# A change to a kernel

A Trainium2 kernel in raw Bass. Each change is traced through the code before it is run; then its result is given, and at the end why.

## The inputs

From the reference program:

~~~python
D_MODEL = 1024
BATCH = 1
SEQ = 1024
DEPTH = 2
DEC_BATCH = 8
DEC_SEQ = 16
PAST_LEN = 256
CHUNK = 64
HEAD_DIM = 64
D_MIX = D_MODEL
D_CONV = D_MIX // 4
CONV_WIDTH = 3
D_ATTN = D_MIX // 2
ATTN_HEADS = D_ATTN // HEAD_DIM
KV_HEADS = 2
GQA_GROUP = ATTN_HEADS // KV_HEADS
D_KV = KV_HEADS * HEAD_DIM
WINDOW = 128
WIN_CHUNKS = WINDOW // CHUNK
ROPE_DIM = HEAD_DIM // 4
ROPE_THETA = 500000.0
D_GMLP = D_MIX // 4
GMLP_HEADS = D_GMLP // HEAD_DIM
GMLP_CHUNK = 128
D_FF = 4 * D_MODEL
D_IN_PROJ = 3 * D_CONV + D_ATTN + 2 * D_KV + 2 * D_GMLP
EPS = 1e-6
kernel_name = "hymba_style_streaming_conv_swa_gmlp"
_drawn_inputs = setup_inputs
def setup_inputs(seed: int = 0) -> dict:
    key = jax.random.key(seed)
    ks = jax.random.split(key, 20)
    f32 = jnp.float32
    def nrm(k, shape, s):
        return jax.random.normal(k, shape, f32) * s
    w_buf = min(WINDOW, PAST_LEN)
    return {
        "x_prompt": nrm(ks[0], (BATCH, SEQ, D_MODEL), 1.0),
        "x_sample": nrm(ks[1], (DEC_BATCH, DEC_SEQ, D_MODEL), 1.0),
        "cache_conv": nrm(ks[2], (DEPTH, DEC_BATCH, CONV_WIDTH - 1, D_CONV), 1.0),
        "cache_k": nrm(ks[3], (DEPTH, DEC_BATCH, w_buf, KV_HEADS, HEAD_DIM), 1.0),
        "cache_v": nrm(ks[4], (DEPTH, DEC_BATCH, w_buf, KV_HEADS, HEAD_DIM), 1.0),
        "w_norm1": 1.0 + nrm(ks[5], (DEPTH, D_MODEL), 0.02),
        "w_in": nrm(ks[6], (DEPTH, D_MODEL, D_IN_PROJ), D_MODEL ** -0.5),
        "w_conv": nrm(ks[7], (DEPTH, CONV_WIDTH, D_CONV), CONV_WIDTH ** -0.5),
        "attn_sinks": nrm(ks[8], (DEPTH, ATTN_HEADS), 1.0),
        "gmlp_ln_g": 1.0 + nrm(ks[9], (DEPTH, D_GMLP), 0.02),
        "gmlp_ln_b": nrm(ks[10], (DEPTH, D_GMLP), 0.02),
        "w_spatial": nrm(ks[11], (DEPTH, GMLP_HEADS, GMLP_CHUNK, GMLP_CHUNK), GMLP_CHUNK ** -0.5),
        "b_spatial": 1.0 + nrm(ks[12], (DEPTH, GMLP_HEADS, GMLP_CHUNK), 0.1),
        "w_group_norm": 1.0 + nrm(ks[13], (DEPTH, D_MIX), 0.02),
        "w_out": nrm(ks[14], (DEPTH, D_MIX, D_MODEL), D_MIX ** -0.5),
        "w_norm2": 1.0 + nrm(ks[15], (DEPTH, D_MODEL), 0.02),
        "w_ff1": nrm(ks[16], (DEPTH, D_MODEL, D_FF), D_MODEL ** -0.5),
        "w_ff2": nrm(ks[17], (DEPTH, D_FF, D_MODEL), D_FF ** -0.5),
        "w_norm_final": 1.0 + nrm(ks[18], (D_MODEL,), 0.02),
    }
def setup_inputs(seed=0):
    import zlib
    import numpy as np
    out = dict(_drawn_inputs(seed))
    spreads = {}
    factors = {'attn_sinks': 6.944,
     'gmlp_ln_g': 21.339,
     'gmlp_ln_b': 20.396,
     'w_group_norm': 2.885,
     'w_norm2': 2.678,
     'w_norm_final': 24.488}
    for name, (base, spread) in spreads.items():
        noise = np.random.default_rng([zlib.crc32(name.encode()), seed]).standard_normal(out[name].shape)
        drawn = base * np.exp(spread * noise) if base else spread * noise
        out[name] = __import__('jax').numpy.asarray(drawn.astype(out[name].dtype))
    for name, factor in factors.items():
        out[name] = (out[name] * factor).astype(out[name].dtype)
    return out
~~~

## The kernel

This version passes the check below. Parts that the changes do not touch are left out, as marked.

~~~python
from contextlib import ExitStack
import numpy as np
import concourse.bass as bass
from concourse import mybir
F32 = mybir.dt.float32
F32R = mybir.dt.float32r
ALU = mybir.AluOpType
ACT = mybir.ActivationFunctionType
AX_X = mybir.AxisListType.X
P = 128
D = 1024
SEQ = 1024
# ... lines 13 to 24 left out
T = (SEQ + DEC_BATCH * DEC_SEQ) // P
TS = T - 1
ROWS = T * P
KD = D // P
# ... lines 29 to 33 left out
AHEAD = 3
# ... lines 35 to 62 left out
    def __init__(self, nc, ctx, name, plan, now, by=1, primed=None):
# ... lines 64 to 66 left out
        self.now, self.by, self.n, self.seen = now, by, 0, {}
# ... lines 68 to 70 left out
    def tick(self, key=None):
        if self.now["l"] == 0:
            self.n += self.by
            self.seen[key] = self.n
        return self.sem, self.by
# ... lines 76 to 81 left out
class Primed:
# ... lines 83 to 85 left out
    def count(self, n):
        return self.sem, n + 1
def program(nc, io, plan):
    (x_prompt, x_sample, cache_conv, cache_k, cache_v, w_norm1, w_in, w_conv, sinks, ln_g, ln_b, w_spatial,
# ... lines 90 to 92 left out
    with ExitStack() as ctx:
# ... lines 94 to 101 left out
        x = place("x", [P, T, D])
# ... lines 103 to 123 left out
        xn = place("xn", [P, 2, D])
        gN = place("gN", [P, D])
        S = place("S", [P, 2, HEADS * P], at=base_n)
# ... lines 127 to 170 left out
        squares = place("squares", [P, D], at=base_r)
        ident = place("ident", [P, P])
# ... lines 173 to 205 left out
        ps = ctx.enter_context(nc.psum_tensor("ps", [P, 8, 512], F32))
        ff_ops = nc.dram_tensor("ff_ops", [DEPTH, len(ROW_OPS), FB, P, 2, 512], F32).ap()
        ff_raw = nc.dram_tensor("ff_raw", [DEPTH, len(ROW_RAW), FB, P, 512], F32).ap()
        x_kept = nc.dram_tensor("x_kept", [DEPTH, T, P, D], F32).ap()
        ff_last = nc.dram_tensor("ff_last", [DEPTH, FB, P, 2, 2, P], F32).ap()
        now = {"l": 0}
# ... lines 212 to 246 left out
        pair_done, x_added, e_added = plain("pair_done"), plain("x_added"), plain("e_added")
        layer_in = sig("layer_in", 16)
        g1_in = sig("g1_in", 16)
# ... lines 250 to 255 left out
        norm_ss, norm_ms, norm_r, xn_ready = sig("norm_ss"), sig("norm_ms"), sig("norm_r"), sig("xn_ready", primed=primed)
# ... lines 257 to 293 left out
            return {"P1": first[:, 0:512], "P2": second[:, 0:512], "P4": second[:, 512:SEQ], "P5": s_one[:],
                    "P6": s_two[:], "P3": s_one[:], "P7": first[:, 512:SEQ]}
        def fop(b, i):
            return now["l"] * FOPS + len(FORD) * (b - CB) + i + 1
        def made(b, kind):
            return now["l"] * FOPS + len(FORD) * (b - CB) + (FORD if b == CB else PORD).index(kind) + 1
        def fslot(b, i):
            return (len(FORD) * (b - CB) + i + 4) % 8
        def fblock(b):
            return now["l"] * SB + b - CB
        def acc_count(b, name):
            return len(FACC) * fblock(b) + FACC[name]
        def row_number(b, k):
            return now["l"] * STORES + len(ROW_OPS) * b + k
        def ring_dmas(n):
            return 1 if kind_of(n) in ROW_RAW else 2
        def raw_rows_sent(b):
            return raw_sent[b % 2], 16 * len(ROW_RAW) * (now["l"] * (FB // 2) + b // 2 + 1)
        def ring_split(n, j):
            done = (n // len(ORDER)) * len(ROW_RAW) + ROW_RAW.index(kind_of(n))
            return HALF * (now["l"] * FGROUPS * len(ROW_RAW) + done) + j + 1
        s_rows = (s1[:], s2[:], s3[:], h_all[:, :, 0:4, HR:ROWS])
        s_full = tuple(view[:, 1] for view in (s1_full, s2_full, s3_full)) + (b_all[:, 1, 0:4, HR:ROWS],)
        def quarter(b, chunk, half):
            return q[:, (2 * b + chunk) % 4, half * HR:(half + 1) * HR].rearrange("p (g n) -> p g n", g=2)
        def product_banks(kind):
            return ps[:, FBANK[kind]:FBANK[kind] + 2, 0:HG]
        def ring_landed(n):
            each = sum(ring_dmas(m) for m in range(n % 4, STAGES, 4))
            return ring_in[n % 4], 16 * (now["l"] * each + sum(ring_dmas(m) for m in range(n % 4, n + 1, 4)))
        def pair_count(n, p):
            return now["l"] * PAIRS + HALF * n + p + 1
        def kind_of(n):
            return ORDER[n % len(ORDER)]
        def sum_count(grp, which, j):
            return now["l"] * SUMS + (grp * 4 + which) * HALF + j + 1
        def pair_bank(n, p):
            return (6, 7, 4, 5, 0, 1)[(HALF * n + p) % 6]
        def final_order(layers):
            return (0, 1, 2, 3, 8, 4, 5, 6, 7) if layers == DEPTH else tuple(range(T))
        def slot_free(i, l):
            j = i - 8
            return l * (j + 1 + U_END) if j < 0 else l * UNITS + j + 1
        def raw_landed(n):
            first = U_OUT + 8
            halves = len([u for u in range(first, min(n + 1, first + 8)) if u % RAW == n % RAW])
            return 16 * (now["l"] * (UNITS // RAW + 8 // RAW) + n // RAW + 1 + halves)
        def released(i):
            return w_used.count(now["l"] * UNITS + (i + 1))
        def first_splits(t):
            return {2: (0,), 3: (1,), 5: (2,), 7: (3,)}.get(t, ())
        def norm_banks(w, t):
            first = (0, 2)[t % 2] if w == 1 else (6, 4)[t % 2]
            return first, first + 1
        def ids_of_w1(b):
            return U_FF + 4 * b
        def load_x(engine, tiles):
            for t in tiles:
                src = x_prompt[0, tile(t), :] if t < TS else x_sample.rearrange("b s d -> (b s) d")
                engine.dma_start(x[:, t, :], src).then_inc(x_in[t], 16)
# ... lines 354 to 360 stand in the diff
            in_k = w_in.rearrange("l (k p) e -> (l k) p e", p=P)
            ff1_k = w_ff1.rearrange("l (k p) e -> (l k) p e", p=P)
            def load(dst, src, signal, key=None):
                sp.dma_start(dst, src, allow_slow_non_contiguous=True).then_inc(*signal.tick(key))
            def unit(n, shift, dst, src):
                l, s = now["l"], n % RAW
                if isinstance(shift, int) and n < RAW:
                    sp.wait_ge(*w_ready.count(l * (UNITS + n - RAW + 1)))
                else:
                    sp.wait_ge(*w_ready.count(l * UNITS + shift + (n - RAW + 1)))
                sp.dma_start(dst, src).then_inc(raw_in[s], 16)
            def rows_unit(n, shift, rows, r0, c0, cols):
                s = n % RAW
                unit(n, shift, raw[:, s, 0:cols], rows[bass.ds(r0, P), c0:c0 + cols])
            def cols_unit(n, shift, ks, k0, c0):
                s = n % RAW
                dst = raw[:, s, :].rearrange("p (k e) -> p k e", k=4)
                unit(n, shift, dst, ks[bass.ds(k0, 4), :, bass.ds(c0, P)].rearrange("k p e -> p k e"))
            def w1_units(n, shift, f0):
                for c in range(2):
                    for hk in range(2):
                        cols_unit(n + 2 * c + hk, shift, ff1_k, now["l"] * KD + 4 * hk, f0 + c * P)
            def store_ops(b, ks):
                for k in ks:
                    o = row_number(b, k)
                    sp.wait_ge(row_lo, row_count(b, k))
                    sp.dma_start(ff_ops[now["l"], k, b], row_op[:, o % 3].bitcast(F32)).then_inc(row_sent[o % 3], 16)
            def store_last(b):
                sp.wait_ge(last_lo, now["l"] * FB + b + 1)
                sp.dma_start(ff_last[now["l"], b], last_op[:].bitcast(F32)).then_inc(last_sent, 16)
            def store_raw(b):
                parts = row_parts(b)
                sp.wait_ge(q_done, now["l"] * CHUNKS + 2 * b + 2)
                for k, name in enumerate(ROW_RAW):
                    sp.dma_start(ff_raw[now["l"], k, b], parts[name]).then_inc(raw_sent[b % 2], 16)
            def store_rows(b):
                store_raw(b)
                store_ops(b, range(len(ROW_OPS)))
                store_last(b)
            def rows_stored(grp):
                stored = row_number(HALF * (grp + 1), 0)
                for n in range(3):
                    sp.wait_ge(row_sent[n], 16 * ((stored - n + 2) // 3))
                for b in (HALF * grp + HALF - 2, HALF * grp + HALF - 1):
                    sp.wait_ge(*raw_rows_sent(b))
                sp.wait_ge(last_sent, 16 * (now["l"] * FB + HALF * (grp + 1)))
            def load_w2(dst, name, grp, half, col):
                f0 = grp * HALF * 2 * P
                rows = w_ff2[now["l"], f0:f0 + HALF * 2 * P, col:col + 512].rearrange("(j h p) e -> h p j e", h=2, p=P)
                sp.dma_start(dst, rows[half]).then_inc(b_in[name], 16)
            def load_ring(n):
                grp = n // len(ORDER)
                if n >= 4:
                    sp.wait_ge(pair_done, pair_count(n - 4, HALF - 1))
                if kind_of(n) in ROW_RAW:
                    src = ff_raw[now["l"], ROW_RAW.index(kind_of(n)), grp * HALF:(grp + 1) * HALF]
                    sp.dma_start(ring[n % 4][:, :, 1, :].bitcast(F32), src.rearrange("j p n -> p j n")).then_inc(
                        ring_in[n % 4], 16)
                    return
                src = ff_ops[now["l"], ROW_OPS.index(kind_of(n)), grp * HALF:(grp + 1) * HALF]
                for h in range(2):
                    sp.dma_start(ring[n % 4][:, :, h, :].bitcast(F32),
                                 src[:, :, h, :].rearrange("j p n -> p j n")).then_inc(ring_in[n % 4], 16)
            def f_units(b):
                if b == CB:
                    sp.wait_ge(*w_ready.count((now["l"] + 1) * UNITS))
                else:
                    sp.wait_ge(f_lo, fop(b - 1, len(FORD) - 1))
                for j in range(4):
                    c, hk = divmod(j, 2)
                    k0, c0 = now["l"] * KD + 4 * hk, (2 * b + c) * P
                    sp.dma_start(raw[:, j, :].rearrange("p (k e) -> p k e", k=4),
                                 ff1_k[bass.ds(k0, 4), :, bass.ds(c0, P)].rearrange("k p e -> p k e")).then_inc(
                                     f_in[j], 16)
            def keep_x(t):
                sp.wait_ge(*out_acc.at(attn_index(1, t)))
                sp.dma_start(x_kept[now["l"], t], x[:, t, :]).then_inc(x_saved, 16)
            def bring_x(part):
                tiles = (slice(0, HALF), slice(HALF, T))[part]
                sp.dma_start(x[:, tiles, :], x_kept[now["l"], tiles].rearrange("t p d -> p t d")).then_inc(
                    x_back[part], 16)
            def load_last(grp):
                src = ff_last[now["l"], grp * HALF:(grp + 1) * HALF]
                sp.dma_start(ring_all[:, 0, 4:8, HR:HR + 512].bitcast(F32),
                             src.rearrange("j p h c n -> p j (h c n)")).then_inc(last_landed, 16)
            for l in range(DEPTH):
                now["l"] = l
                for cb in range(6):
                    if cb == 4:
                        sp.wait_ge(*norm_T.at((1, TS)))
                        sp.nop(nofuse=True)
                        load(ccin[:], cache_conv[l].rearrange("b j c -> (b j) c"), mid_in)
                        load(gG[:], w_group[bass.ds(l, 1), 768:1024].broadcast_to([P, 256]), mid_in)
                        load(wnat[:], w_spatial[l].rearrange("g i j -> i g j"), mid_in)
                        for b in range(DEC_BATCH):
                            load(kc[64 * (b % 2):64 * (b % 2) + 64, b // 2, :],
                                 cache_k[l, b, CHUNK:2 * CHUNK].rearrange("r h d -> r (h d)"), mid_in, "last")
# ... lines 458 to 463 stand in the diff
                def query_units(ks):
                    for k in ks:
                        rows_unit(U_Q + k, 0, in_rows, l * D + k * P, COL_Q, 512)
                in_units(U_KVU, COL_KVU, 512)
                for k in range(0, KD, 2):
                    n = U_VG + k // 2
                    unit(n, 0, raw[:, n % RAW, :].rearrange("p (k e) -> p k e", k=2),
                         in_k[l * KD + k:l * KD + k + 2, :, COL_VG:COL_VG + 256].rearrange("k p e -> p k e"))
                query_units(range(RAW))
                sp.wait_ge(*ws_done.at("act"))
                sp.nop(nofuse=True)
                sp.wait_ge(*ws_zero.at(None))
                sp.nop(nofuse=True)
                for b in range(DEC_BATCH):
                    load(wsS[16 * b:16 * b + 16, :, 16 * b:16 * b + 16], wsT[0:16, :, 0:16], diag_in, "last")
                query_units(range(RAW, KD))
                sp.wait_ge(*mixed_full.at(TS))
                sp.nop(nofuse=True)
                load(vs[0:64], cache_v[l, :, CHUNK:2 * CHUNK].rearrange("b r h d -> r b (h d)"),
                     vs_in)
                for b in range(DEC_BATCH):
                    load(vs[64:80, b, :], v_sb[16 * b:16 * b + 16, TS, :], vs_in, "last")
                for part in range(2):
                    for n in range(2):
                        for j in range(4):
                            i = U_OUT + 8 * part + 4 * n + j
                            cols = slice(n * 512, n * 512 + 512)
                            s = i % RAW
                            if part == 1:
                                r0 = l * D + 256 + HD * j
                                unit(i, 0, raw[0:HD, s, :], out_rows[bass.ds(r0, HD), cols])
                                sp.dma_start(raw[HD:P, s, :], out_rows[bass.ds(r0 + HD * G4, HD), cols]).then_inc(
                                    raw_in[s], 16)
                            else:
                                unit(i, 0, raw[:, s, :], out_rows[bass.ds(l * D + (0, 1, 6, 7)[j] * P, P), cols])
                w1_units(ids_of_w1(0), 0, 0)
                for t in range(T):
                    keep_x(t)
                for b in range(1, CB):
                    w1_units(ids_of_w1(b), 0, b * 2 * P)
                f_units(CB)
                store_rows(0)
                store_rows(1)
                f_units(CB + 1)
                store_rows(2)
                f_units(CB + 2)
                for b in range(CB + 1, FB - 1):
                    store_raw(b - 1)
                    store_ops(b - 1, range(4))
                    store_last(b - 1)
                    if b + 2 < FB:
                        f_units(b + 2)
                last = FB - 1
                sp.wait_ge(f_lo, fop(last, 6))
                load_w2(b11, "b11", 0, 0, 0)
                store_raw(last - 1)
                store_ops(last - 1, (0, 1))
                rows_stored(0)
                sp.wait_ge(f_used, fop(last, 2))
                load_ring(0)
                store_ops(last - 1, (2, 3))
# ... lines 525 to 557 left out
                if l + 1 < DEPTH:
# ... lines 559 to 561 left out
                    load(gN[:], w_norm1[bass.ds(l + 1, 1), :].broadcast_to([P, D]), g1_in)
# ... lines 563 to 568 left out
        def _(pool):
            for sem in primed:
                pool.nop(nofuse=True).then_inc(sem, 1)
            nc.gpsimd.memset(ident[:], 0.0).then_inc(ident_set, 1)
# ... lines 573 to 575 left out
            nc.gpsimd.affine_select(out=ident[:], in_=ident[:], compare_op=ALU.not_equal, fill=1.0, base=0,
# ... lines 577 to 581 left out
            def powers():
                for t in range(T):
                    pool.wait_ge(*norm_ss.at(t))
                    here()
                    nc.gpsimd.tensor_scalar(ms[:, t:t + 1], ss[:, t:t + 1], 1.0 / D, EPS, ALU.mult,
# ... lines 587 to 590 left out
            def next_powers(layers):
                for k, t in enumerate(final_order(layers)):
                    pool.wait_ge(next_ss, layers * T + k + 1)
                    here()
                    nc.gpsimd.tensor_scalar(ms[:, t:t + 1], ss[:, t:t + 1], 1.0 / D, EPS, ALU.mult,
# ... lines 596 to 601 left out
            for l in range(DEPTH):
# ... lines 603 to 615 left out
                load(lng[:], ln_g[bass.ds(l, 1), :].broadcast_to([P, 256]), layer_in)
                load(lnb[:], ln_b[bass.ds(l, 1), :].broadcast_to([P, 256]), layer_in)
                load(bsp[:, 0, :], b_spatial[l].rearrange("g p -> p g"), layer_in)
                load(sink[:, 0, :], sinks[bass.ds(l, 1), :].broadcast_to([P, HEADS]), layer_in)
                for b in range(DEC_BATCH):
                    load(bsp[16 * b:16 * b + 16, 1, :],
                         b_spatial[l, :, 0:16].rearrange("g p -> p g"), layer_in)
                    load(sink1[16 * b:16 * b + 16, :],
                         sinks[bass.ds(l, 1), b:b + 1].broadcast_to([16, 1]), layer_in, "last")
# ... lines 625 to 652 left out
                load(gN[:], w_norm2[bass.ds(l, 1), :].broadcast_to([P, D]), g2_in)
                powers()
                if l == DEPTH - 1:
                    pool.wait_ge(pair_done, pair_count(STAGES - 4, HALF - 1))
                    pool.dma_start(gN[:], w_final.rearrange("(a d) -> a d", a=1).broadcast_to([P, D])).then_inc(fin_in, 16)
# ... lines 658 to 661 left out
        def _(act):
            def split(ids, cols=512):
                for i in ids:
                    l, n = now["l"], i
                    act.wait_ge(raw_in[n % RAW], raw_landed(n))
                    act.wait_ge(*w_used.count(slot_free(i, l)))
# ... lines 668 to 676 left out
            def next_sum(layers, t):
                k = final_order(layers).index(t)
                if layers == 0:
                    act.wait_ge(x_in[t], 16)
                elif t < HALF:
                    act.wait_ge(x_added, (layers - 1) * PAIRS + HALF * (STAGES - 3) + t + 1)
                    act.wait_ge(pair_done, layers * PAIRS - 3 * HALF)
                elif t < TS:
                    act.wait_ge(x_added, (layers - 1) * PAIRS + HALF * (STAGES - 1) + t - HALF + 1)
                else:
                    act.wait_ge(e_added, layers * 2 * FGROUPS)
                if layers > 0 or k >= 1:
                    act.wait_ge(next_ss, layers * T + k)
                nc.scalar.activation(squares[:], x[:, t, :], ACT.Square,
                                     accum_out=ss[:, t:t + 1]).then_inc(next_ss, 1)
# ... lines 692 to 708 left out
            def square_part(c, g):
                act.wait_ge(*relu_done.count(now["l"] * 2 * CB * GROUPS + h_count(c, g)))
# ... lines 711 to 748 left out
                elif n == 0:
                    act.wait_ge(f_used, fop(FB - 1, 3))
                else:
                    act.wait_ge(f_used, fop(FB - 1, 6))
                w = {"P1": b11, "P2": b21, "P3": b22, "P4": b21, "P5": b11, "P6": b11, "P7": b12}[kind]
                for j in range(HALF):
                    if kind in ("P1", "P2", "P3"):
                        act.wait_ge(b_in[{"P1": "b11", "P2": "b21", "P3": "b22"}[kind]], 16 * (l * FGROUPS + grp + 1))
                    else:
                        act.wait_ge(t_made, sum_count(grp, ("P5", "P6", "P7", "P4").index(kind), j))
                    nc.scalar.activation(wh[:, HALF * half + j, :], w[:, j, :], ACT.Copy).then_inc(op_hi, 1)
            def z_high(grp, js):
                act.wait_ge(b_in["b12"], 16 * (now["l"] * FGROUPS + grp + 1))
                act.wait_ge(z_used, 2 * (now["l"] * FGROUPS + grp) + js[0] // 2)
                for j in js:
                    nc.scalar.activation(zh[j % 2], b12[:, j, :].rearrange("p (a n) -> p a n", a=KD),
                                         ACT.Copy).then_inc(z_hi_done, 1)
            def f_high(b, kind):
                i = FORD.index(kind)
                m = len(FORD) * (b - CB) + i
                if m < 4:
                    act.wait_ge(*released(ids_of_w1(1) + m))
                elif m < 8:
                    act.wait_ge(*released(ids_of_w1(2) + (0, 2, 1, 3)[m - 4]))
                else:
                    act.wait_ge(f_used, now["l"] * FOPS + m - 7)
                if kind in FSUM:
                    act.wait_ge(f_sum, len(FSUM) * fblock(b) + FSUM[kind])
                else:
                    act.wait_ge(f_in[FRAW[kind]], 16 * (fblock(b) + 1))
                nc.scalar.activation(wh[:, fslot(b, i), :], raw[:, FRAW[kind], :], ACT.Copy).then_inc(f_hi, 1)
            def s_high(which, pair):
                act.wait_ge(s_raw, now["l"] * 8 + 2 * which + pair + 1)
                pieces = slice(2 * pair, 2 * pair + 2)
                nc.scalar.activation(s_rows[which][:, 0, pieces, :], s_full[which][:, pieces, :],
                                     ACT.Copy).then_inc(s_hi, 1)
            def first_copy(b):
                rows_kept(2 * b)
                act.wait_ge(f_used, fop(b, 0))
                nc.scalar.activation(quarter(b, 1, 0), product_banks("P1"), ACT.Copy).then_inc(t1_set, 1)
            def relu_quarter(b, name, chunk, half):
                n = ("C11", "C22", "C21", "C12").index(name)
                act.wait_ge(f_acc, acc_count(b, name))
                nc.scalar.activation(quarter(b, chunk, half), quarter(b, chunk, half), ACT.Relu).then_inc(f_relu, 1)
                act.wait_ge(f_relu, 4 * fblock(b) + n + 1)
                ins = nc.scalar.activation(quarter(b, chunk, half), quarter(b, chunk, half), ACT.Square)
                if name in ("C21", "C12"):
                    ins.then_inc(q_done, 1)
            def ring_high(n):
                if kind_of(n) in ROW_RAW:
                    act.wait_ge(*ring_landed(n))
                    for j in range(HALF):
                        nc.scalar.activation(ring[n % 4][:, j, 0, :], ring[n % 4][:, j, 1, :].bitcast(F32),
                                             ACT.Copy).then_inc(ring_hi, 1)
            def copy_part(n, p):
                grp = n // len(ORDER)
                if n == 0:
                    act.wait_ge(*raw_rows_sent(FB - 2))
                    act.wait_ge(row_lo, row_count(FB - 2, len(ROW_OPS) - 1))
                    act.wait_ge(last_lo, now["l"] * FB + FB - 1)
                act.wait_ge(pair_done, pair_count(n, p))
# ... lines 810 to 820 stand in the diff
                ahead = AHEAD if l == 0 else HALF
                if l > 0:
                    act.wait_ge(op_lo, l * OPS)
                    act.wait_ge(pair_done, l * PAIRS - HALF)
                for t in range(T):
                    split(first_splits(t))
                    norm_high(1, t)
                    if t + ahead < T:
                        next_sum(l, t + ahead)
                split(range(4, 8))
                act.wait_ge(*cc_T.at(None))
                nc.scalar.activation(ccT[:], ps[:, 7, 0:32].rearrange("p (c n) -> p c n", c=2),
                                     ACT.Copy).then_inc(*cc_done.tick())
                def conv_a(c):
                    for g in range(GROUPS):
                        act.wait_ge(*(conv_full.at((3 * c, g)) if g < GROUPS - 1 else released(6 * c + 1)))
                        if c == 1:
                            act.wait_ge(*yc_done.at((0, GROUPS - 1)))
                        nc.scalar.activation(aT[:, g * GW:(g + 1) * GW], ps[:, (4, 0)[(3 * c) % 2] + g, 0:GW],
                                             ACT.Copy).then_inc(*a_done.tick((c, g)))
                def conv_state(c):
                    act.wait_ge(*zst_T.at(c))
                    nc.scalar.activation(cp_out[:, c * P:(c + 1) * P], ps[0:2, 7, 0:P], ACT.Copy).then_inc(
                        *zst_out.tick((c, 0)))
                    nc.scalar.activation(cs_out[:, :, c * P:(c + 1) * P],
                                         ps[0:DEC_BATCH, 7, P:3 * P].rearrange("b (j n) -> b j n", j=2), ACT.Copy).then_inc(
                        *zst_out.tick(c))
                conv_a(0)
                split(range(8, 12))
                conv_state(0)
                conv_a(1)
                split(range(U_KVU, U_KVU + 4))
                split(range(U_KVU + 4, U_KVU + 8))
                def keys_turned(t):
                    act.wait_ge(*kT_full.at(t))
                    nc.scalar.activation(kT[:, tile(t)], ps[:, 6 + t % 2, 0:P], ACT.Copy).then_inc(*kT_done.tick(t))
                for t in range(T):
                    if t < T:
                        if t == TS:
                            split(range(U_VG, U_VG + 4))
                        act.wait_ge(*(kvu_full.at(t) if t < TS else released(U_KVU + 7)))
                        if t >= 2:
                            act.wait_ge(*kT_full.at(t - 2))
                        elif t == 0:
                            act.wait_ge(*xn_ready.at((1, TS)))
                        bank = ps[:, 4 + t % 2, :]
                        nc.scalar.activation(kn[:, t % 2, :], bank[:, 0:P], ACT.Copy).then_inc(*kn_raw.tick(t))
                        nc.scalar.activation(v_sb[:, t, :], bank[:, P:2 * P], ACT.Copy).then_inc(
                            *kvu_done.tick((t, "v")))
                        nc.scalar.activation(u_sb[:, t, :], bank[:, 2 * P:512], ACT.Gelu).then_inc(*kvu_done.tick(t))
                    if t == 1:
                        conv_state(1)
                    if t >= 1:
                        keys_turned(t - 1)
                def gate_rows(t):
                    act.wait_ge(*(vg_full.at(t) if t < TS else released(U_VG + 3)))
                    if t >= 2:
                        act.wait_ge(*mixed_full.at(t - 2))
                    nc.scalar.activation(vn[:, t % 2, :], ps[:, t % 2, 0:256], ACT.Gelu).then_inc(*vg_done.tick(t))
                def gate_square(t):
                    act.wait_ge(*y_raw.at(t))
# ... lines 882 to 1065 left out
                if l + 1 < DEPTH:
                    for t in range(HALF):
                        next_sum(l + 1, t)
                else:
                    for t in final_order(DEPTH):
                        next_sum(DEPTH, t)
        @block.vector
        def _(dve):
# ... lines 1074 to 1079 left out
            def lo_unit(n, slot, count, cols=512):
                dve.wait_ge(w_hi_done, count)
# ... lines 1082 to 1086 left out
            def normalise(w, t):
# ... lines 1088 to 1092 left out
                dve.wait_ge(*(g1_in if w == 1 else g2_in).at(None))
                V.scalar_tensor_tensor(xn[:, t % 2, :], x[:, t, :], rs[:, t:t + 1], gN[:], ALU.mult,
# ... lines 1095 to 1102 left out
            def rotate(src, heads, t, done):
                v = src.rearrange("p (h d) -> p h d", d=HD)
                c = cosb[:, t, :].unsqueeze(1).broadcast_to([P, heads, ROPE])
                s0 = sinb[:, t, 0:8].unsqueeze(1).broadcast_to([P, heads, 8])
                s1 = sinb[:, t, 8:16].unsqueeze(1).broadcast_to([P, heads, 8])
# ... lines 1108 to 1113 left out
            def conv_z(c):
# ... lines 1115 to 1121 left out
                for g in range(GROUPS):
                    cb = 3 * c + 1
                    bank = ps[:, (4, 0)[cb % 2] + g, :]
                    dve.wait_ge(*(conv_full.at((cb, g)) if g < GROUPS - 1 else released(2 * cb + 1)))
# ... lines 1126 to 1142 left out
            def conv_gate(c):
                for g in range(GROUPS):
                    cb = 3 * c + 2
                    dve.wait_ge(*(conv_full.at((cb, g)) if g < GROUPS - 1 else released(2 * cb + 1)))
                    V.tensor_tensor(yc[:, c, g * GW:(g + 1) * GW], ps[:, (4, 0)[cb % 2] + g, 0:GW],
# ... lines 1148 to 1153 left out
            def by_head(v, w):
                return v.rearrange("p (b h) -> p b h", b=2).unsqueeze(3).broadcast_to([P, 2, 4, w])
# ... lines 1156 to 1176 left out
            def mixed_rows(t):
# ... lines 1178 to 1180 left out
                V.tensor_tensor(yat[:], ps[:, 7, :].rearrange("p (h n) -> p h n", h=G4),
                                gcT[:, 2:6].unsqueeze(2).broadcast_to([P, G4, P]), ALU.mult)
                V.tensor_tensor(ycg[:], yc[:, :, tile(t)], gcT[:, 0:2].unsqueeze(2).broadcast_to([P, 2, P]),
# ... lines 1184 to 1215 left out
            def final_rows(k):
# ... lines 1217 to 1222 left out
                V.scalar_tensor_tensor(y_rows[k], x[:, t, :].rearrange("p (k n) -> p k n", k=2), rs[:, t:t + 1],
                                       gN[:].rearrange("p (k n) -> p k n", k=2), ALU.mult, ALU.mult).then_inc(fin_y, 1)
# ... lines 1225 to 1383 left out
            def add_pair(n, p):
# ... lines 1385 to 1399 left out
                elif kind == "P5":
                    both = x[:, 0:TS, 512:1024].rearrange("p (r t) d -> p r t d", r=2)[:, :, p, :]
                    ins = V.tensor_tensor(both, bank.unsqueeze(1).broadcast_to([P, 2, 512]), both, ALU.add)
# ... lines 1403 to 1407 left out
                elif kind == "P7":
                    link(V.tensor_tensor(part[p][:], bank, part[p][:], ALU.add))
                    rows = x[:, HALF + p, :].rearrange("p (n d) -> p n d", n=2)
                    ins = V.tensor_tensor(rows, part[p][:].unsqueeze(1).broadcast_to([P, 2, 512]), rows, ALU.add)
# ... lines 1412 to 1423 left out
            for l in range(DEPTH):
# ... lines 1425 to 1467 left out
                def gate_mix(t):
# ... lines 1469 to 1473 left out
                    link(V.tensor_tensor(yg[:].rearrange("p (g d) -> p g d", g=4),
                                         ps[:, 2 + t % 2, 0:256].rearrange("p (g d) -> p g d", g=4),
                                         bsp[:, kind, :].unsqueeze(2).broadcast_to([P, 4, HD]), ALU.add))
# ... lines 1477 to 1699 left out
        def _(pe):
# ... lines 1701 to 1704 left out
            def unit_ready(i):
                pe.wait_ge(*w_ready.count(now["l"] * UNITS + i + 1))
# ... lines 1707 to 1728 left out
            def cols_by_rows(out, g, first_id, ks=range(KD)):
                for k in ks:
                    i = first_id + k // 4
                    if g == 0 and k % 4 == 0:
                        pe.wait_ge(*w_ready.count(now["l"] * UNITS + i + 1))
# ... lines 1734 to 1740 left out
            def norm_turn(w, t):
# ... lines 1742 to 1744 left out
                for k in range(KD):
                    bank = norm_banks(w, t)[k // 4]
                    ins = pe.transpose(ps[:, bank, (k % 4) * P:(k % 4 + 1) * P], xn[:, t % 2, tile(k)], ident[:])
                ins.then_inc(*norm_T.tick((w, t)))
            def conv_cols(cb, g, ks=range(KD)):
                if ks[0] == 0 and cb >= 2:
                    c, kind = divmod(cb - 2, 3)
                    pe.wait_ge(*(a_done, z_done, yc_done)[kind].at((c, g)))
                elif ks[0] == 0 and cb == 1:
# ... lines 1754 to 1757 left out
                ins = cols_by_rows(ps[:, (4, 0)[cb % 2] + g, 0:GW], g, 2 * cb, ks=ks)
                if g < GROUPS - 1 and ks[-1] == KD - 1:
                    ins.then_inc(*conv_full.tick((cb, g)))
            def conv_state(c):
# ... lines 1762 to 1766 left out
                pe.transpose(ps[0:2, 7, 0:P], zT[:, SEQ:SEQ + 2], ident[:])
                z_streams = zT[:, 2 + SEQ:].rearrange("p (b n) -> p b n", b=DEC_BATCH)
                for j in range(2):
                    ins = pe.transpose(ps[0:DEC_BATCH, 7, (1 + j) * P:(2 + j) * P], z_streams[:, :, DEC_SEQ + j],
                                       ident[:])
# ... lines 1772 to 1787 left out
            def gated_turn(t):
                pe.wait_ge(*yg_ready.at(t))
                pe.wait_ge(*(ygT_done.at(t - 2) if t >= 2 else kT_done.at(TS - t)))
                pe.transpose(ps[:, 6 + t % 2, 0:P], u_sb[:, t, 0:P], ident[:])
                pe.transpose(ps[:, 6 + t % 2, P:2 * P], u_sb[:, t, P:2 * P], ident[:]).then_inc(*ygT_full.tick(t))
            def q_turn(t):
# ... lines 1794 to 1796 left out
                for h in range(G4):
                    ins = pe.transpose(ps[:, 2, h * P:(h + 1) * P], qn[:, h * P:(h + 1) * P], ident[:])
# ... lines 1799 to 1832 left out
            def p_turn(t):
# ... lines 1834 to 1837 left out
                for h in range(HEADS):
                    ins = pe.transpose(ps[0:n, 5 + h // 4, (h % 4) * P:(h % 4 + 1) * P],
                                       S[:, t % 2, h * n:(h + 1) * n], ident[:])
# ... lines 1841 to 1893 left out
            def ff1(b, groups=range(GROUPS), chunks=(0, 1)):
                l = now["l"]
                for cc in chunks:
                    c = 2 * b + cc
                    for g in groups:
                        if c >= 2:
                            pe.wait_ge(*relu_done.count(l * 2 * CB * GROUPS + h_count(c - 2, g)))
# ... lines 1901 to 1903 left out
            def ff1_by_depth(b):
                l, i0 = now["l"], ids_of_w1(b)
                for k in range(KD):
                    for cc in range(2):
# ... lines 1908 to 1911 left out
                        for g in range(GROUPS):
                            if k == 0:
                                pe.wait_ge(*relu_done.count(l * 2 * CB * GROUPS + h_count(2 * b + cc - 2, g)))
# ... lines 1915 to 1921 left out
            def ff1_product(b, i):
                kind, slot = FORD[i], fslot(b, i)
                if b == CB:
# ... lines 1925 to 1927 left out
                    if kind == "P2":
                        pe.wait_ge(*relu_done.count((now["l"] + 1) * 2 * CB * GROUPS))
# ... lines 1930 to 1940 left out
                rows = f_rows[kind]
                for g in range(2):
                    cols = slice(g * HG, (g + 1) * HG)
                    for k in range(4):
                        w = slice(k * P, (k + 1) * P)
                        ins = product(ps[:, FBANK[kind] + g, 0:HG], wh[:, slot, w], wl[:, slot, w],
                                      rows[:, 0, k, cols], rows[:, 1, k, cols], k == 0, k == 3)
                ins.then_inc(f_used, 1)
            def z_rows(grp, js):
                if js[0] == 0:
                    if grp > 0:
                        pe.wait_ge(e_added, 2 * (now["l"] * FGROUPS + grp))
                for j in js:
                    pe.wait_ge(z_lo_done, (now["l"] * FGROUPS + grp) * HALF + j + 1)
                    ins = product(ps[:, 3, :].rearrange("p (a n) -> p a n", a=KD), last_in[:, j, 0, 0, :],
                                  last_in[:, j, 1, 0, :], zh[j % 2], zl[j % 2], j == 0, False)
                ins.then_inc(z_used, 1)
            def eighth_rows(n):
                kind, grp, half = kind_of(n), n // len(ORDER), n % 2
                done = 2 * (now["l"] * FGROUPS + grp)
                if kind == "P1":
                    pe.wait_ge(last_landed, 16 * (now["l"] * FGROUPS + grp + 1))
                    if grp > 0:
                        pe.wait_ge(e_added, done - 1)
                    else:
                        pe.wait_ge(f_acc, acc_count(FB - 1, "C12"))
                    for j in range(HALF):
                        s = HALF * half + j
                        product(ps[:, 2, :], last_in[:, j, 0, 0, :], last_in[:, j, 1, 0, :], wh[:, s, :], wl[:, s, :], j == 0, False)
                if kind == "P2":
                    for j in range(HALF):
                        s = HALF * half + j
                        product(ps[:, 2, :], last_in[:, j, 0, 1, :], last_in[:, j, 1, 1, :], wh[:, s, :], wl[:, s, :], False,
                                j == HALF - 1)
                    z_rows(grp, (2, 3))
                if kind == "P3":
                    for j in range(HALF):
                        s = HALF * half + j
                        product(ps[:, 3, :], last_in[:, j, 0, 1, :], last_in[:, j, 1, 1, :], wh[:, s, :], wl[:, s, :], False,
                                j == HALF - 1)
            def pair_product(n, p):
                kind, half = kind_of(n), n % 2
                if p == HALF - 1:
                    eighth_rows(n)
                if p == 1 and kind == "P2":
                    z_rows(n // len(ORDER), (0, 1))
                r = HALF * n + p
                if r >= 6:
                    pe.wait_ge(x_added, pair_count(0, 0) + r - 6)
                elif r in (0, 2, 4):
                    pe.wait_ge(f_acc, acc_count(FB - 1, ("U3", "U4", "C12")[r // 2]))
                for j in range(HALF):
                    if p == 0:
                        if kind_of(n) in ROW_RAW:
                            pe.wait_ge(ring_lo, ring_split(n, j))
                        elif j == 0:
                            pe.wait_ge(*ring_landed(n))
                        pe.wait_ge(op_lo, op_count(n, j))
                    s = HALF * half + j
                    f = ring[n % 4]
# ... lines 2001 to 2008 stand in the diff
                    if l > 0 and t == 0:
                        pe.wait_ge(x_added, l * PAIRS - 2 * HALF)
                        pe.wait_ge(e_added, l * 2 * FGROUPS)
                    if l > 0 and t < HALF:
                        now["l"] = l - 1
                        pair_product(STAGES - 1, t)
                        now["l"] = l
                    if l > 0 and t == HALF:
                        pe.wait_ge(x_added, l * PAIRS)
                    if l > 0 and t == 0:
# ... lines 2019 to 2024 stand in the diff
                for cb in range(1, 6):
                    for g in range(GROUPS):
                        conv_cols(cb, g)
                        if cb == 1 and g == 0:
                            pe.wait_ge(*mid_in.at("last"))
                            pe.nop(nofuse=True)
                            for c in range(2):
                                ins = pe.transpose(ps[:, 7, 16 * c:16 * c + 16], ccin[0:16, c * P:(c + 1) * P],
                                                   ident[0:16, 0:16])
                            ins.then_inc(*cc_T.tick())
                    if cb == 2:
                        conv_state(0)
                def keys_turn(t):
                    pe.wait_ge(*k_rot.at(t))
                    if t >= 2:
                        pe.wait_ge(*kT_done.at(t - 2))
                    else:
                        pe.wait_ge(*(z_done.at((1, 2)) if t == 0 else zst_out.at(1)))
                    pe.transpose(ps[:, 6 + t % 2, 0:P], kn[:, t % 2, :], ident[:]).then_inc(*kT_full.tick(t))
                for t in range(T):
                    if t < T:
                        pe.wait_ge(*(kvu_done.at(t - 2) if t >= 2 else z_done.at((1, t))))
                        ins = rows_by_cols(ps[:, 4 + t % 2, :], t, U_KVU, list(range(KD)))
                        if t < TS:
                            ins.then_inc(*kvu_full.tick(t))
                    if t == 1:
                        conv_state(1)
                    if t >= 1:
                        keys_turn(t - 1)
                for i in range(T + 3):
                    if i < T:
                        pe.wait_ge(*(vg_done.at(i - 2) if i >= 2 else yc_done.at((1, i))))
                        ins = gate_cols(i)
                        if i < TS:
                            ins.then_inc(*vg_full.tick(i))
                    if i == 0:
                        keys_turn(TS)
                        pe.wait_ge(*kvu_done.at(TS))
                        for g in range(4):
                            ins = pe.transpose(ps[:, 4, g * P:(g + 1) * P], wnat[:, g, :], ident[:])
                        ins.then_inc(*prep_T.tick("ws"))
                        pe.wait_ge(*kvu_done.at(TS - 1))
                        for b in range(4):
                            ins = pe.transpose(ps[:, 5, b * P:(b + 1) * P], kc[:, b, :], ident[:])
                        ins.then_inc(*prep_T.tick("kc"))
                    if 2 <= i < T + 2:
                        spatial_mix(i - 2)
                    if i == T:
                        rows_by_cols(ps[:, 0, :], 0, U_Q, range(KD // 2, KD), sum_of=range(KD)).then_inc(*q_full.tick(0))
                    if i == T + 1:
                        pe.wait_ge(*qn_raw.at(0))
                        rows_by_cols(ps[:, 0, :], 1, U_Q, range(0, KD // 2), sum_of=range(KD))
                    if i >= 3:
                        gated_turn(i - 3)
                    if i == TS:
                        pe.wait_ge(*vg_done.at(TS))
                        rows_by_cols(ps[:, 0, :], 0, U_Q, range(0, KD // 2), sum_of=range(KD))
                for i in range(T):
                    if i >= 1:
                        q_turn(i - 1)
# ... lines 2085 to 2146 left out
_INS = ["x_prompt", "x_sample", "cache_conv", "cache_k", "cache_v", "w_norm1", "w_in", "w_conv", "attn_sinks",
# ... lines 2148 to 2150 left out
_OUTS = [(1, SEQ, D), (DEC_BATCH, DEC_SEQ, D), (DEPTH, 1, 2, 256), (DEPTH, 1, P) + _KV, (DEPTH, 1, P) + _KV,
# ... lines 2152 to 2161 left out
def kernel(**inputs):
# ... lines 2163 to 2167 left out
    for _ in range(2):
# ... lines 2169 to 2178 left out
~~~

## The check

Each version is built for the chip and then run in the instruction-level simulator with its race detector on. The run must end, and the outputs must be finite and agree with the reference within bounds. A version can fail by a data race, a semaphore race, a deadlock, NaN or inf, wrong values, a read of memory that it has not written, or a refusal by the build. The simulator fills memory that was never written with NaN and refuses most reads of bytes that still belong to an earlier tile.

## Change 1, to the kernel above

~~~diff
--- before.py
+++ after.py
@@ -354,7 +354,6 @@
         @block.sync
         def _(sp):
             load_x(sp, (0,))
-            sp.dma_start(gN[:], w_norm1[0:1, :].broadcast_to([P, D])).then_inc(*g1_in.tick(None))
             load_x(sp, (1, 2))
             in_rows = w_in.rearrange("l d e -> (l d) e")
             out_rows = w_out.rearrange("l d e -> (l d) e")
@@ -458,6 +457,8 @@
                     col = COL_CONV + (cb % 3) * 256 + (cb // 3) * P
                     for hk in range(2):
                         cols_unit(2 * cb + hk, 0, in_k, l * KD + 4 * hk, col)
+                        if l == 0 and cb < 2:
+                            load_x(sp, ((3,), (4, 5), (6,), (7, 8))[2 * cb + hk])
                 def in_units(first, col, cols):
                     for k in range(KD):
                         rows_unit(first + k, 0, in_rows, l * D + k * P, col, cols)
@@ -810,11 +811,11 @@
                 if grp > 0:
                     act.wait_ge(x_added, pair_count(n - 2, p))
                 nc.scalar.activation(part[p][:], ps[:, pair_bank(n, p), :], ACT.Copy).then_inc(part_set, 1)
+            now["l"] = 0
+            act.dma_start(gN[:], w_norm1[0:1, :].broadcast_to([P, D])).then_inc(*g1_in.tick(None))
             act.wait_ge(const_set, 1)
             nc.scalar.activation(es[:], ones[:], ACT.Square).then_inc(tables_in, 1)
-            next_sum(0, 0)
-            load_x(act, range(3, T))
-            for t in range(1, AHEAD):
+            for t in range(AHEAD):
                 next_sum(0, t)
             for l in range(DEPTH):
                 now["l"] = l
@@ -2001,8 +2002,12 @@
                     ins = product(ps[:, pair_bank(n, p), :], f[:, j, 0, tile(p)], f[:, j, 1, tile(p)],
                                   wh[:, s, :], wl[:, s, :], j == 0, j == HALF - 1)
                 ins.then_inc(pair_done, 1)
+            def keep_turning(count):
+                for _ in range(count):
+                    pe.transpose(ps[:, 7, 0:P], ident[:], ident[:])
             pe.wait_ge(ident_set, 2)
             pe.wait_ge(const_set, 2)
+            keep_turning(28)
             for l in range(DEPTH):
                 now["l"] = l
                 for t in range(T + 5):
@@ -2019,6 +2024,8 @@
                         pe.wait_ge(x_added, l * PAIRS - HALF)
                     if t < T:
                         norm_turn(1, t)
+                    if l == 0 and t < 4:
+                        keep_turning(4)
                     if 4 <= t < 13:
                         g, third = divmod(t - 4, 3)
                         conv_cols(0, g, (range(0, 3), range(3, 6), range(6, 8))[third])
~~~

### Trace

1. The hunks in order.
   - sync prologue: the DMA of `w_norm1[0:1]` into `gN`, which ticks `g1_in`, is removed.
   - sync loop: for `l == 0 and cb < 2`, a `load_x` of tiles 3 to 8 follows each `cols_unit`; it touches `x` and `x_in[t]`.
   - act prologue: `now["l"] = 0`, the `gN` DMA with `g1_in.tick(None)`, the act-issued `load_x(act, range(3, T))` removed, and the separate `next_sum(0, 0)` folded into `for t in range(AHEAD)`.
   - pe: `keep_turning(count)` is defined, writing `ps[:, 7, 0:P]` from `ident`; it is called with 28 before the layer loop.
   - pe loop: `keep_turning(4)` after `norm_turn(1, t)` for `l == 0 and t < 4`.

2. Count of `g1_in`. `tick` adds only when `self.now["l"] == 0`, then sets `seen[key] = self.n`. The pool block's `for l in range(DEPTH)` precedes act's body in program text and may leave `now["l"]` at 1, in which case a bare tick would not be counted. The added `now["l"] = 0` covers this: the tick adds 16 and records the key. The other tick is sync's `load(gN[:], w_norm1[bass.ds(l + 1, 1), :]...)`; lines 559 to 561, which may alter `now`, are left out. If that load counts, both orders end at the same n and the same `seen[None]`; if not, n is 16 in both. The printed reader, `dve.wait_ge(*(g1_in if w == 1 else g2_in).at(None))`, stands in a later block. The numbers are unchanged.

3. Can two increments of `g1_in` meet one wait? There are now two issuers, act for layer 0 and sync for layer 1. The layer 1 load overwrites `gN` after pool's `load(gN[:], w_norm2...)` has written `w_norm2` there. That must itself follow the layer 0 normalise reads, and each of those follows a vector wait on `g1_in`. The guarding waits stand in left-out lines, but it is those waits that protect the bytes of `gN`, not sync's queue. The Trainium skill's DMA page says two DMAs on one queue are not ordered by the queue anyway, so the old placement supplied no ordering that has been lost. The printed lines give no route for the second 16 to arrive before the first wait.

4. Is the `gN` DMA legal on act, and are its bytes free? It has the same source and destination as the removed one, is plain fp32 with no cast, and act already issued plain `x` loads. `gN = place("gN", [P, D])` has no `at`. `S` is placed at `base_n` with 2 * 8 * 128 * 4 = 8192 bytes, the size of `xn` (2 * 1024 * 4), and it is written only in attention. No earlier write to `gN` is printed. It is the first instruction act issues, so no wait holds it.

5. Which tiles does sync load? T = (1024 + 128) / 128 = 9 and TS = 8. The prologue gives 0, then 1 and 2. Index `2 * cb + hk` runs 0, 1, 2, 3 for cb = 0 and 1, giving (3), (4, 5), (6), (7, 8). With the prologue, 0 to 8 appear once each, so every `x_in[t]` reaches exactly 16. At l = 1 the guard stops a repeat. Tile 8 takes the `x_sample` branch, since `t < TS` is false.

6. Can the new place deadlock? Act needs tile 3 for `next_sum(0, 3)` at t = 0, tile 4 at t = 1, tile 5 at t = 2, and tile 8 at t = 5. Act splits unit 0 only at t = 2, from `first_splits`. Sync's `unit` waits first: for n < RAW with l = 0 it is `w_ready.count(0)`, the base state. `f_units` indexes `raw[:, j, :]` for j up to 3, so RAW is at least 4, and units 0 to 3 all take that branch. If the signal is primed, pool's opening nops supply the 1. No wait on a split stands before any of the four `load_x` calls; the first can come with unit 4, at cb = 2. The `cb == 4` wait on `norm_T.at((1, TS))` is later still. There is no cycle.

7. `next_sum` order. With layers = 0, `final_order(0)` is range(9), so k = t. Trips: t = 0 waits `x_in[0]` only; t = 1 waits `next_ss` 1; t = 2 waits `next_ss` 2. In the loop t = 0 takes tile 3 with wait 3, and t = 5 takes tile 8 with wait 8. Each `Square` into `squares` therefore follows completion of the one before, as the printed `act.wait_ge(next_ss, layers * T + k)` demands. `next_sum` does not read `now`. The readers of `x` are ordered by these waits on DMA completion, whichever engine issued the load.

8. `keep_turning` operands. Output `ps[:, 7, 0:P]` is 128 fp32 in one 2 KiB bank. Both inputs are `ident`, fp32 [128, 128], starting at partition 0, the same kinds as `norm_turn` passes. Is `ident` complete? Pool's `memset` ticks `ident_set` once, and `affine_select` stands below it; pe waits `ident_set` >= 2 before the 28. The tail of the `affine_select` statement is left out, but the same threshold guards the later `norm_turn` reads. Reading one SBUF tensor as both operands is a pair of reads and makes no hazard.

9. Who else touches bank 7 then? At l = 0, t = 0 to 3: `norm_banks(1, t)` gives banks 0, 1 or 2, 3, so act's and vector's splitting of normalised rows stays there. `conv_cols(0, g)` starts at t = 4 on `(4, 0)[0] + g`, banks 4, 5, 6. `pair_product` uses 6, 7, 4, 5, 0, 1, but only for l > 0 here or at the layer end. The first printed use of bank 7 is the `ccin` transposes at cb = 1, g = 0, after all 44 extra turns. Act reads `ps[:, 7, 0:32]` after `cc_T`. Does that order the unsignalled turns before the read? The PSUM and TensorE pages of the Trainium skill state that matmuls complete in program order and their writes land in issue order, so the increment on the last `ccin` transpose covers them. No bank conflict appears in the printed lines; set-up in lines 1074 to 1079 and 1701 to 1704 is not seen.

10. Stale values or bits in bank 7? The two `ccin` transposes write columns 0 to 31 on all 128 partitions, replacing the identity values act would otherwise read. The turns set written bits in columns 0 to 127. Later printed bank 7 users at layer 0 are transposes, which overwrite, or groups such as `pair_product` whose first product passes `j == 0` as its start. No accumulation picks up identity values.

11. Neighbours on pe: the extra turns carry no wait or increment, so `norm_T` still comes from the last real transpose `ins`, inside `norm_turn`. At t = 0 the four turns follow that tick; the next `norm_turn` writes other banks. No count shifts.

12. Weighing. No fault was followed to an end. The riskiest new access is the unsignalled PE write of bank 7, closed by in-order TensorE completion together with the `cc_T` wait before act's first read. Second is the moved `g1_in` tick, closed by `now["l"] = 0`. What doubt remains is hidden set-up use of bank 7. The forecast is that the version passes.

Verdict before the run: it passes the check (chance of passing: 90 in 100).

### Result

The version passed the check. It also gave the right result on a Trainium2 chip.

## Why change 1 passed

A near version failed with a data race:

~~~text
RaceCondition: Single-core race (core 0)
READ(gN_67) without proper synchronization with prior op WRITE(gN_67) that updates g1_in to 32, but this READ only waited on g1_in >= 16. The prior op is SDMA packets on HWDGE queue of SP (qSPDynamicHW) engines 0,1,2,3,4,5,6,7,8,9,10,11,12,13,14,15 (#360 on engine 0).
Prior Instruction I-736 :  SP DMACopy wait:S[pair_done]>=100 out=[dt.float32@gN_67_set:[[1024, 128], [1, 1024]]] in=[dt.float32@in_w_norm1_set+1024:[[0, 128], [1, 1024]]] queue=qSPDynamicHW mode=Copy oob_is_err=True cce_op=AluOpType.bypass single_packet=False ant_dge_precooked=True  update:S[g1_in]+=16
[cut]
~~~

From that version to this one:

~~~diff
--- before.py
+++ after.py
@@ -812,4 +812,5 @@
                     act.wait_ge(x_added, pair_count(n - 2, p))
                 nc.scalar.activation(part[p][:], ps[:, pair_bank(n, p), :], ACT.Copy).then_inc(part_set, 1)
+            now["l"] = 0
             act.dma_start(gN[:], w_norm1[0:1, :].broadcast_to([P, D])).then_inc(*g1_in.tick(None))
             act.wait_ge(const_set, 1)
~~~

The change could most easily break in the count of `g1_in`. `tick` adds only under `if self.now["l"] == 0:`, yet the instruction increments the semaphore by 16 regardless. The `gN` load used to be emitted in the sync prologue, before any printed layer loop. It now sits in act's body, traced after sync's and pool's `for l in range(DEPTH)` loops, which leave the shared layer index at 1 if pool sets it as sync's printed `now["l"] = l` does. The added `now["l"] = 0` makes the moved tick count again.

The near version differs by that line alone. Its message shows the result: I-736, SP's load of `w_norm1` at offset 1024 (layer 1), takes `g1_in` to 32, while a read of `gN` waited only on 16. The 16 from layer 0's load already meets that wait, so nothing orders the read after I-736. The instruction increments were unchanged; only the build-time count was wrong. The reader is likely `normalise` with `w == 1` in layer 1, but the part of the message shown does not name it. How `at` forms its number is in left-out lines, so the step from the missing tick to 16 is inferred. The rule comes from the printed `tick` and the message, not from a skill page.

The trace in hindsight. Step 2 decided it: it saw that a bare tick "would not be counted" and that `now["l"] = 0` covers this. It did not follow the miss to a layer 1 wait of 16 against a needed 32. Recounted: tiles 0 to 8 once each, 28 + 16 = 44 turns, `next_ss` waits 3 and 8. Steps 2 and 3 rest on left-out lines (`at`, lines 559 to 561, the guards on `gN`), as do step 4's claims about `S` and act's first instruction, and step 9's set-up. The passing run settles the doubts on hidden bank 7 use, the `gN` guards and a deadlock for the check; the chip run gave right values.

To carry over. When a load whose semaphore is counted at build time by a helper that reads shared state, here `tick` under `now["l"] == 0`, moves into another engine's block, check what that state holds where the line is now traced, because the chip increments whether or not the helper counts.
